# A change to a kernel

A Trainium2 kernel in Tile. Each change is traced through the code before it is run; then its result is given, and at the end why.

## The inputs

From the reference program:

~~~python
D_MODEL = 1024
BATCH = 1
SEQ = 512
DEPTH = 1
CHUNK = 64
HEAD_DIM = 64
D_A = 384
HEADS_A = D_A // HEAD_DIM
D_B = 256
HEADS_B = D_B // HEAD_DIM
D_C = 384
HEADS_C = D_C // HEAD_DIM
D_MIX = D_A + D_B + D_C
IN_COLS = 2 * D_A + 3 * D_B + 2 * D_C
CONV_A_WIDTH = 31
CONV_B_WIDTH = 3
SG_BLOCK = 128
PEER_HEADS = 8
D_KEY = 256
N_KEYS = 128
N_EXPERTS = N_KEYS * N_KEYS
TOPK = 16
PEER_BLOCK = 128
PLE_DIM = 256
EPS = 1e-6
DEPTH_2 = 2
N_A_LAYERS = DEPTH_2 // 2
N_B_LAYERS = DEPTH_2 - N_A_LAYERS
SSM_DIM = D_MODEL
SSM_GROUP_DIM = 16
SSM_GROUPS = SSM_DIM // SSM_GROUP_DIM
SSM_STATE = 64
SSM_CHUNK = 128
N_HEADS = 8
Q_BLOCK = 128
REL_BUCKETS = 32
REL_MAX_EXACT = REL_BUCKETS // 2
REL_MAX_DIST = 128
D_FF = 2816
CONV_WIDTH = 3
NEG_INF = -1e30
_drawn_inputs = setup_inputs
def setup_inputs(seed=0):
    out = dict(first_inputs(seed))
    for name, value in second_inputs(seed + 1).items():
        if name != "x":
            out[name + "_2"] = value
    return out
def setup_inputs(seed=0):
    import zlib
    import numpy as np
    out = dict(_drawn_inputs(seed))
    spreads = {}
    factors = {'ln_a_b': 5.007,
     'ln_c_g': 4.753,
     'ln_c_b': 8.0,
     'g_ffn': 5.452,
     'g_ple': 6.415,
     'ssm_norm_2': 5.335,
     'ssm_lambda_re_2': 64.0,
     'k_norm_2': 9.032,
     'attn_norm_2': 2.739,
     'lambda_k1_2': 4.478,
     'lambda_k2_2': 5.076,
     'ple_norm_2': 5.181,
     'subln_2': 3.206,
     'ffn_conv_b_2': 3.332}
    for name, (base, spread) in spreads.items():
        noise = np.random.default_rng([zlib.crc32(name.encode()), seed]).standard_normal(out[name].shape)
        drawn = base * np.exp(spread * noise) if base else spread * noise
        out[name] = __import__('jax').numpy.asarray(drawn.astype(out[name].dtype))
    for name, factor in factors.items():
        out[name] = (out[name] * factor).astype(out[name].dtype)
    return out
~~~

## The kernel

This version passes the check below. Parts that the changes do not touch are left out, as marked.

~~~python
import heapq
import math
from contextlib import ExitStack
import concourse.bass as bass
import concourse.tile as tile
from concourse import mybir
F32 = mybir.dt.float32
F32R = mybir.dt.float32r
BF16 = mybir.dt.bfloat16
I32 = mybir.dt.int32
U16 = mybir.dt.uint16
AF = mybir.ActivationFunctionType
ALU = mybir.AluOpType
AX = mybir.AxisListType
PSUM = bass.MemoryType.PSUM
DRAM = bass.MemoryType.DRAM
P = 128
T = 512
NB = T // P
KT = 8
# ... lines 21 to 27 left out
class K:
    def __init__(self, tc, I, O, es):
# ... lines 30 to 35 left out
        self.pm = es.enter_context(tc.tile_pool(name="pm", bufs=2, space=PSUM))
        self.px = es.enter_context(tc.tile_pool(name="px", bufs=4, space=PSUM))
        self.dp = es.enter_context(tc.tile_pool(name="dp", bufs=1, space=DRAM))
        self.order, self.n_dma, self.n_prep, self.at = [], 0, 0, 0
        self.now, self.seq, self.queue = 0, 0, []
        self.bg = []
# ... lines 42 to 48 stand in the diff
    RING = 12
    def tmp(self, shape=(P, T), dt=F32, tag="t", bufs=None):
        return self.tp.tile(list(shape), dt, tag="t", name=self.name(tag), bufs=self.RING)
    def stage(self, name):
# ... lines 53 to 62 stand in the diff
        return self.px.tile(list(shape), F32, tag="x", name=self.name(name))
    def later(self, n, f):
        self.seq += 1
        heapq.heappush(self.queue, (self.now + n, self.seq, f))
# ... lines 67 to 73 left out
    def split(self, hi, lo, src, scale=None, lag=1):
        nc = self.nc
        def low():
            if scale is None:
                nc.vector.tensor_tensor(lo, src, hi.bitcast(F32), ALU.subtract)
            else:
                nc.vector.scalar_tensor_tensor(out=lo, in0=src, scalar=scale, in1=hi.bitcast(F32), op0=ALU.mult, op1=ALU.subtract)
        if scale is None:
            nc.scalar.activation(hi, src, AF.Copy)
        else:
            nc.scalar.activation(hi, src, AF.Copy, scale=scale)
# ... lines 85 to 89 left out
    def dma_to(self, i):
        while self.n_dma < min(i, len(self.order)):
# ... lines 92 to 94 left out
            if len(s.src.shape) == 3:
                dst = dst.rearrange("p (a b) -> p a b", a=s.src.shape[1])
            self.nc.sync.dma_start(dst, s.src)
            self.n_dma += 1
    def prep_to(self, i):
        nc = self.nc
        while self.n_prep < min(i, len(self.order)):
# ... lines 102 to 108 left out
            nc.scalar.activation(s.hi, s.raw, AF.Copy)
# ... lines 110 to 119 left out
        t.matmul(ps, wh, xh, start=start, stop=False)
        t.matmul(ps, wl, xh, start=False, stop=False)
        t.matmul(ps, wh, xl, start=False, stop=stop)
    def lin(self, rhs, post, w=T):
        s = self.next_strip()
        assert s.n == len(rhs), (s.n, len(rhs))
        ps = self.mm((P, w))
# ... lines 127 to 136 left out
    def lin2(self, rhs, *posts, first=False):
        n = len(rhs)
        ss = [self.next_strip(), self.next_strip(self.LA - 1)]
        pss = [self.mm() for _ in posts]
# ... lines 141 to 148 left out
        for s, ps, post in zip(ss, pss, posts):
            self.prod(ps, s, rhs, n - 1, n)
            self.done(post, ps)
    def run_bg(self, n):
        self.credit = min(self.credit, 0) + n
        while self.credit > 0 and self.bg:
            cost, f = self.bg.pop(0)
# ... lines 156 to 160 left out
    def norm_begin(self, gains):
        self.acc = self.acc_tile()
        self.xn = [self.ap.tile([P, KT, 2, T], F32R, tag="xn", name=self.name("xn"), bufs=2) for _ in gains]
# ... lines 164 to 178 left out
    def rstd_cols(self, acc, scale):
        nc = self.nc
        ps = self.px_(name="px")
        for b in range(NB):
            nc.tensor.matmul(ps[:, b : b + 1], acc[:, b * P : b * P + P], self.ones[:, 0:1], start=True, stop=True)
        r = self.sp.tile([P, NB], F32, tag="rc", name=self.name("rc"))
        nc.scalar.activation(r, ps[:, 0:NB], AF.Sqrt, scale=scale, bias=self.eps)
        r2 = self.sp.tile([P, NB], F32, tag="rc2", name=self.name("rc2"))
        nc.vector.reciprocal(r2, r)
        return r2
    def bcast_cols(self, r):
        nc = self.nc
        ps = self.px_(name="px")
        for b in range(NB):
            nc.tensor.matmul(ps[:, b * P : b * P + P], r[:, b : b + 1].to_broadcast([P, P]), self.ident, start=True, stop=True)
        o = self.ap.tile([P, T], F32, tag="rstd", name=self.name("rstd"), bufs=2)
        nc.scalar.copy(o, ps)
        return o
    def norm_stat(self, st):
        def cols():
            st["rc"] = self.rstd_cols(self.acc, 1.0 / 1024)
            self.later(1, bcast)
        def bcast():
            st["rstd"] = self.bcast_cols(st["rc"])
        self.later(1, cols)
    def setup(self):
        nc, I = self.nc, self.I
        self.ident = self.cp.tile([P, P], F32, name="ident")
        self.vec = self.cp.tile([P, I["vecs"].shape[1]], F32, name="vec")
# ... lines 208 to 261 left out
    def head_ln(self, y, out):
# ... lines 263 to 273 left out
        def scale(psb):
# ... lines 275 to 281 left out
        ps = self.px_((P, NB, 2), "psv")
# ... lines 283 to 285 left out
        nc.scalar.activation(r, ps, AF.Sqrt, scale=scale, bias=self.eps)
# ... lines 287 to 313 left out
    def mix_in(self, after):
# ... lines 315 to 326 left out
        def scaled(ps, tag, bufs=0):
            t = self.loc(tag=tag, bufs=bufs) if bufs else self.tmp(tag=tag)
            nc.vector.tensor_tensor(t, ps, st["rstd"], ALU.mult)
# ... lines 330 to 362 left out
        def ln_v(j, yn):
            nc.scalar.activation(yn, yn, AF.Identity, scale=self.v("ln_c_g")[:, j : j + 1], bias=self.v("ln_c_b")[:, j : j + 1])
            def turn():
                pt = self.px_((P, NB, P), "pt")
                for b in range(NB):
                    nc.tensor.transpose(pt[:, b, :], yn[:, b * P : b * P + P], self.ident)
                vT = self.loc((P, NB, P), tag="vT", bufs=3)
                nc.scalar.copy(vT, pt)
                st["vT", j] = vT
            self.later(1, turn)
        def p_u(j):
            def f(ps):
                u = scaled(ps, "uu")
                vT = st["vT", j]
                pmx = self.px_((P, NB, P), "pmx")
                for hh in range(2):
                    h = 2 * j + hh
                    o = slice(hh * 64, hh * 64 + 64)
                    for b in range(NB):
# ... lines 382 to 390 left out
        def p_xb(j):
            def f(ps):
# ... lines 393 to 396 left out
                nc.scalar.activation(c, t, AF.Copy, scale=w[:, 2:3])
                def taps():
                    for k in (1, 0):
                        o = 2 - k
                        nc.vector.scalar_tensor_tensor(
                            out=c[:, o:], in0=t[:, : T - o], scalar=w[:, k : k + 1], in1=c[:, o:], op0=ALU.mult, op1=ALU.add
# ... lines 403 to 429 left out
    def residual(self, ks, src, after, late=1, fill=False):
# ... lines 431 to 446 left out
        pss = [self.px_(name="mm") if fill else self.mm() for _ in ss]
        for s, ps in zip(ss, pss):
# ... lines 449 to 453 left out
        for m, (s, ps) in enumerate(zip(ss, pss)):
            prod(ps, s, n - late, n)
            self.done(post(m), ps)
        for m in range(len(ss), 8):
            s, ps = self.next_strip(), self.mm()
# ... lines 459 to 461 left out
    R = 56
    EARLY = 32
    SLOW = 1.6
    RB = 1
    GG = 4
    TC = 32
    HT = 8
    NV = 4
    CV = 4
    TD = T - P
# ... lines 472 to 486 left out
    def plan_peer(self):
        I, R = self.I, self.R
# ... lines 489 to 493 left out
        first += [su[e] for e in ahead[sum(what == "u" for what, _ in self.q_order()) :]]
# ... lines 495 to 497 left out
        late = [s for e, s in enumerate(su) if e not in ahead]
# ... lines 499 to 503 left out
    def peer(self):
        nc, I = self.nc, self.I
        xq = self.rhs(self.xn[0])
        TC, R, TD = self.TC, self.R, self.TD
        NC = TD // TC
        gd = self.dp.tile([NC, P, P, TC], F32, name="gd")
        sd = self.dp.tile([R, P, TD], F32, name="sd")
        xd = self.dp.tile([P, KT, T], F32, name="xd")
        so = self.tc.tile_pool(name="po", bufs=1)
        po = so.__enter__()
        self.first = po.tile([P, 4, P], F32, name="first")
        self.two = po.tile([P, 2, self.EARLY], I32, name="two")
        st = self.tc.tile_pool(name="pk", bufs=1)
# ... lines 517 to 529 stand in the diff
        for i in range(8):
            o = zd[:, 8 * i : 8 * i + 8, :]
            self.bg.insert(2 * i + 1, (0, lambda o=o: nc.gpsimd.dma_start(o, zero.unsqueeze(1).to_broadcast([P, 8, 112]))))
        n = self.ap.tile([P, KT, 2, TD], F32R, tag="xn", name="n", bufs=2)
        nt = self.accs.rearrange("p a b -> p (a b)")
        st_ = {}
        def p_q(m):
# ... lines 537 to 543 stand in the diff
                    nk = self.tmp(tag="nk")
                    nc.vector.tensor_tensor(nk, self.x[:, k, :], st_["rstd"], ALU.mult)
                    self.later(1, lambda: normed(k, nk))
            return f
        def scores(m, q):
            h, s = divmod(m, 2)
            sc = self.px_((P, NB, P), "sc")
            for b in range(NB):
                nc.tensor.matmul(sc[:, b, :], q[:, b * P : b * P + P], sk[:, m, :], start=True, stop=True)
            def top():
                for b in range(NB):
                    self.top16(vals[:, b, h, s, :], idx[:, b, h, s, :], sc[:, b, :], P)
            self.later(1, top)
        def normed(k, nk):
# ... lines 558 to 560 left out
            nc.scalar.activation(ng, nk[:, 0:P], AF.Copy, scale=g)
            def turn():
                pt = self.px_((P, P), "pnt")
                nc.tensor.transpose(pt, ng, self.ident)
                nc.scalar.copy(nt[:, k * P : k * P + P], pt)
            self.later(1, turn)
        nr = self.rhs(n)
        def p_s(e):
            def f(ps):
                g = self.tmp((P, TD), tag="gs")
# ... lines 571 to 573 left out
        self.bg_rate, self.credit = sum(c for c, _ in self.bg) / 8, 0
        self.norm_stat(st_)
        self.lin2(xq, p_q(0), p_q(1))
        done = 0
        for what, i in self.q_order()[2:]:
            if what == "q":
                self.lin(xq, p_q(i))
            else:
                self.lin(nr, p_s(i), w=TD)
# ... lines 583 to 604 stand in the diff
            gx = self.dense(nr, gd, sd, xd, step)
        so.__exit__(None, None, None)
        return gx
    def peer_tail(self, gx, after):
        nc = self.nc
        self.pp, head = {}, None
        for m in range(8):
# ... lines 612 to 615 left out
            ps = self.mm((P, NB, P), "pt")
            c = slice(m * P, m * P + P)
            for b, k in enumerate((7, 0, 1, 2)):
# ... lines 619 to 624 left out
        for _ in head:
            pass
    def top16(self, v, i, src, w):
# ... lines 628 to 630 left out
        t = self.tmp((P, w), tag="mr")
        nc.vector.match_replace(out=t, in_to_replace=v[:, 0:8], in_values=src, imm_value=-3.0e38)
        nc.vector.max(v[:, 8:16], t)
# ... lines 634 to 645 stand in the diff
            items = []
            hs = slice(4 * half, 4 * half + 4)
            def cands():
# ... lines 649 to 654 left out
                nc.vector.tensor_copy(fi, idx[:, b, hs])
                nc.vector.tensor_scalar(out=fi[:, :, 0, :], in0=fi[:, :, 0, :], scalar1=128.0, scalar2=None, op0=ALU.mult)
                for dst, src, eng in ((d["c"], vals[:, b, hs], nc.vector), (d["k"], fi, nc.gpsimd)):
                    for i0, ni, nj, at in self.CAND:
                        o = dst[:, hs, at : at + ni * nj].rearrange("p h (i j) -> p h i j", i=ni)
                        x = src[:, :, 0, i0 : i0 + ni].unsqueeze(3).to_broadcast([P, 4, ni, nj])
                        y = src[:, :, 1, 0:nj].unsqueeze(2).to_broadcast([P, 4, ni, nj])
                        eng.tensor_tensor(o, x, y, ALU.add)
            items.append((1.0, cands))
            def top(h):
                self.top16(d["v"][:, h, :], d["i"][:, h, :], d["c"][:, h, :], NCD)
            items += [(0.6, lambda h=h: top(h)) for h in range(4 * half, 4 * half + 4)]
# ... lines 667 to 673 stand in the diff
                sm = self.sp.tile([P, 8], F32, tag="sm", name=self.name("sm"))
                nc.vector.tensor_reduce(sm, ex, AX.X, ALU.add)
                rs = self.sp.tile([P, 8], F32, tag="rs", name=self.name("rs"))
                nc.vector.reciprocal(rs, sm)
                d["g"] = loc((P, 8, 16), tag="gate") if b else self.first[:, 0, :].rearrange("p (a b) -> p a b", b=16)
                nc.vector.tensor_tensor(d["g"], ex, rs.unsqueeze(2).to_broadcast([P, 8, 16]), ALU.mult)
            sh = [P, 16, NCD]
            def look(h):
                if h < 4 * half + 4:
                    eq = loc((P, 16, NCD), tag="eq", bufs=1 + self.LG)
                    nc.vector.tensor_tensor(
                        eq, d["i"][:, h, :].unsqueeze(2).to_broadcast(sh), iota[:, 0:NCD].unsqueeze(1).to_broadcast(sh), ALU.is_equal
                    )
                    nc.gpsimd.tensor_tensor(eq, eq, d["k"][:, h, :].unsqueeze(1).to_broadcast(sh), ALU.mult)
# ... lines 688 to 691 left out
            if half:
                items += [(0.3, soft)]
            items += [(self.LC, lambda h=h: look(h)) for h in range(4 * half, 4 * half + 4 + self.LG)]
            if not half:
                return items
            items.insert(len(items) - 3, (0.5, soft2))
# ... lines 698 to 707 left out
            def trans():
                pt = self.px_((P, 3, P), "pt")
                nc.tensor.transpose(pt[:, 0, :], d["ef"][:, 0, :], self.ident)
# ... lines 711 to 726 stand in the diff
        n = TD // HT
        def front(i):
            t0 = i * HT
# ... lines 730 to 742 stand in the diff
                    nc.scalar.activation(gh[:, t, :], oh1[:, :, t], AF.Copy, scale=g)
                else:
                    nc.vector.tensor_scalar(out=gh[:, t, :], in0=iota, scalar1=e1, scalar2=g, op0=ALU.is_equal, op1=ALU.mult)
            F[i] = oh2, gh
        def mid(i):
            oh2, gh = F.pop(i)
            M[i] = []
            for q in range(HT // 4):
                pg = self.px_((P, 4, P), "pg")
                for t in range(4 * q, 4 * q + 4):
                    nc.tensor.matmul(pg[:, t % 4, :], oh2[:, t, :], gh[:, t, :], start=True, stop=True)
                M[i].append(pg)
        def back(i):
            for q, pg in enumerate(M.pop(i)):
                c, o = divmod(i * HT + 4 * q, self.TC)
                copy = nc.scalar.copy if q or i % 4 < self.CV else nc.vector.tensor_copy
                copy(gb[:, c % 2, :, o : o + 4].rearrange("p e t -> p t e"), pg)
# ... lines 760 to 763 left out
        def put():
            c, e = pieces.pop(0)
            nc.scalar.dma_start(gd[c, :, e], gb[:, c % 2, e])
# ... lines 767 to 773 stand in the diff
            k = P // HT
            more = nxt[b]
            if b > 1:
                h = rows[: len(rows) * (b - 1) // 2]
                rows = rows[len(h) :]
                z = [(i / max(1, len(more)), x) for i, x in enumerate(more)] + [(i / max(1, len(h)), x) for i, x in enumerate(h)]
                more = [x for _, x in sorted(z, key=lambda t: t[0])]
            for j in range(k):
                i = b * k - k + j
                bg.append((self.FC, lambda i=i: front(i)))
                if i >= 1:
                    bg.append((0.0, lambda i=i: mid(i - 1)))
                if i >= 2:
                    bg.append((0.0, lambda i=i: back(i - 2)))
                m = -(-len(more) // (k - j))
                bg += more[:m]
                more = more[m:]
        bg += [(0.0, lambda: mid(n - 1)), (0.0, lambda: back(n - 2)), (0.0, lambda: back(n - 1)), (0.0, rest)]
        self.bg += bg
    SLOTS = 5
    def first_block(self, nt):
        nc, I = self.nc, self.I
        gate, ei, s, act = (self.first[:, j, :] for j in range(4))
        ei = ei.bitcast(I32)
        rows = I["rows_uv"]
# ... lines 799 to 805 stand in the diff
            nc.vector.scalar_tensor_tensor(out=u, in0=u, scalar=1.0, in1=nt, op0=ALU.mult, op1=ALU.mult, accum_out=s[:, j : j + 1])
        def early(i):
            if i == 0:
                nc.vector.tensor_scalar(out=self.two[:, 0, 0:E], in0=ei[:, 0:E], scalar1=1, scalar2=None, op0=ALU.logical_shift_left)
                nc.vector.tensor_scalar(out=self.two[:, 1, 0:E], in0=self.two[:, 0, 0:E], scalar1=1, scalar2=None, op0=ALU.bitwise_or)
            for j in range(3) if i == 0 else ():
                gather(x[:, j % 4, :], half, self.two[:, 0, j : j + 1])
            if i + 3 < E:
                gather(x[:, (i + 3) % 4, :], half, self.two[:, 0, i + 3 : i + 4])
            dot(i, x[:, i % 4, :])
        def slot(j):
            j %= self.SLOTS
            return pairs[:, j, :] if j < 2 else self.gx[:, 2 * j - 4 : 2 * j - 2, :].rearrange("p a b -> p (a b)")
        def fetch(j):
            if j < E:
# ... lines 821 to 823 left out
        def gated(a, b):
            nc.scalar.activation(act[:, a:b], s[:, a:b], AF.Gelu_apprx_tanh)
        def add(j):
            v, a, acc = slot(j)[:, 8 * P :], act[:, j : j + 1], self.gx[:, 7, :]
            if j == 0:
                nc.vector.tensor_scalar(out=acc, in0=v, scalar1=a, scalar2=None, op0=ALU.mult)
            else:
                nc.vector.scalar_tensor_tensor(out=acc, in0=v, scalar=a, in1=acc, op0=ALU.mult, op1=ALU.add)
        def step(j):
            if j == 0:
                for i in range(k):
                    fetch(i)
# ... lines 836 to 849 stand in the diff
        TC, R, TD, GG = self.TC, self.R, self.TD, self.GG
# ... lines 851 to 862 stand in the diff
        costs, at, to = sum(c for c, _ in items), 0.0, 0
        for it in items:
            at += it[0]
            n = round(np_ * at / costs)
            self.bg += prep[to:n] + [it]
            to = n
        total = sum(c for c, _ in self.bg)
        slow = self.SLOW
        L = self.LEAD
        ahead = {e: i for i, e in enumerate(self.ahead())}
        rates = [1.0 if e + L in ahead or e + L >= P else slow for e in range(P)]
        scale = total / sum(rates[:-4])
        rates = [r * scale for r in rates]
        def load(e):
            if e >= P:
                return
            if e % GG == 0:
                t = self.loc((P, NC, GG, TC), tag="G", bufs=2)
                nc.sync.dma_start(t, gd[:, :, e : e + GG, :].rearrange("c p e t -> p c e t"))
                G[e // GG] = t
            if e in ahead:
                S[e] = self.tmp((P, TD), tag="gs")
                nc.sync.dma_start(S[e], sd[ahead[e]])
        def gated(e, s):
            t = self.tmp((P, TD), tag="ga")
            nc.vector.tensor_tensor(
                t.rearrange("p (c t) -> p c t", t=TC), s.rearrange("p (c t) -> p c t", t=TC), G[e // GG][:, :, e % GG, :], ALU.mult
            )
            a = self.loc((P, 2, TD), F32R, tag="A", bufs=self.LEAD + 1)
            self.split(a[:, 0, :], a[:, 1, :], t, lag=int(e > 1))
            A[e] = a
        def p_s(e):
            def f(ps):
                s = self.tmp((P, TD), tag="gs")
                nc.scalar.activation(s, ps, AF.Gelu_apprx_tanh)
                gated(e, s)
            return f
        def unit_u(e):
            load(e + 4)
            if e in ahead:
                self.prep_to(self.at + 1 + self.LA)
                gated(e, S.pop(e))
            elif e < P:
                self.lin(nr, p_s(e), w=TD)
# ... lines 907 to 911 left out
        for e in range(P):
            unit_u(e + L)
            s, a = self.next_strip(), A.pop(e)
            for b in range(3):
                o = slice(b * P, b * P + P)
                for i, (x, ws) in enumerate(((0, (s.hi, s.lo)), (1, (s.hi,)))):
                    for w in ws:
                        for h in range(2):
                            last = e == P - 1 and x == 1
                            nc.tensor.matmul(pv[2 * b + h], a[:, x, o], w[:, h * T : h * T + T], start=(e == 0 and i == 0 and w is s.hi), stop=last)
            self.tick()
            self.run_bg(rates[e])
            if e == P - 3:
                self.run_bg(100000)
                nc.scalar.dma_start(self.x, xd)
            if e == P - 2:
                self.ple_fetch(0)
        self.run_bg(100000)
        self.drain()
# ... lines 931 to 937 stand in the diff
        p = [Strip(self.I[f"w_pe{i}"][m], KT) for m in range(2)]
        self.order += p[:1] + g[:6] + p[1:] + g[6:]
    def ple_fetch(self, i):
        self.pT = [self.tmp(tag="pT") for _ in range(2)]
        for k in range(2):
            self.nc.scalar.dma_start(self.pT[k], self.I[f"pT{i}"][:, k, :])
    def ple_load(self):
        self.ph = self.st.tile([P, 2, 2, T], F32R, tag="ph", name=self.name("ph"))
# ... lines 946 to 956 left out
    def ple_head(self):
        self.pp = {}
        for _ in self.ple_proj(0):
            pass
    def ple(self, after):
# ... lines 962 to 964 left out
        def gate(m):
            def f(ps):
                t = self.tmp(tag="pt")
                nc.vector.tensor_tensor(t, ps, st["rstd"], ALU.mult)
# ... lines 969 to 975 left out
        self.few = True
        self.norm_stat(st)
        self.lin2(xn, gate(0), gate(1))
        for m in range(2, 6):
            self.lin(xn, gate(m))
        self.few = False
        for _ in self.ple_proj(1):
            pass
        for m in range(6, 8):
            self.lin(xn, gate(m))
        self.drain()
    L = 8
    NCH = T // 8
    def ssm_prep(self):
        nc, I = self.nc, self.I
        QP = 2
# ... lines 992 to 995 left out
        def s(shape=(P, 32), dt=F32):
            n[0] += 1
            return self.loc(shape, dt, tag=f"s{n[0]}")
# ... lines 999 to 1014 left out
        def exps():
            nc.scalar.activation(dt, par[:, 0, :], AF.Exp)
            tt(ld, par[:, 1:3, :], dt.unsqueeze(1).to_broadcast([P, 2, 32]), ALU.mult)
            nc.scalar.activation(mag, ld[:, 0, :], AF.Exp)
# ... lines 1019 to 1036 left out
        def cmul(o, w, a, b):
            sh = [P, 32, w]
            ar, ai = (pw[:, j, :, a : a + 1].to_broadcast(sh) for j in (0, 1))
# ... lines 1040 to 1048 left out
        def powers():
            V.memset(pw[:, 0, :, 0], 1.0)
            V.memset(pw[:, 1, :, 0], 0.0)
            tt(pw[:, :, :, 1], ang, mag.unsqueeze(1).to_broadcast([P, 2, 32]), ALU.mult)
# ... lines 1053 to 1079 left out
        def turns(t, b):
            V.memset(t[:, 0, :, 0], 1.0)
            V.memset(t[:, 1, :, 0], 0.0)
            for i in range(3):
                w = 1 << i
                sh = [P, 32, w]
                ar, ai = (rot[:, j, :, b + i : b + i + 1].to_broadcast(sh) for j in (0, 1))
# ... lines 1087 to 1107 left out
        items = [(0.3, loads), (0.3, exps), (2.5, angles), (2.5, powers), (1.5, reverse), (2.5, factor), (0.5, rotor)]
        items += [(1.2, eighth)] * 3 + [(1.1, lambda i=i: square(i, i + 1)) for i in range(5)]
        items += [(2.0, lambda: turns(lo, 0)), (2.0, lambda: turns(hi, 3))]
        def part(q):
            ps_ = slice(q * QP, (q + 1) * QP)
            d = {}
            sh = [P, QP, 16]
# ... lines 1115 to 1154 left out
            def m2():
                pt = self.px_((P, 2 * QP, P), "m2p")
# ... lines 1157 to 1203 left out
        for q, (_, _, a, b) in enumerate(parts):
# ... lines 1205 to 1237 left out
    def ssm(self, stat, after):
        nc = self.nc
        NCH = self.NCH
        with self.tc.tile_pool(name="ssm", bufs=1) as self.st:
# ... lines 1242 to 1253 left out
                    nc.vector.tensor_tensor(u[m], v(ps), v(st["rstd"]), ALU.mult)
# ... lines 1255 to 1364 left out
    def ffn_order(self):
        at, o = 0, []
        for n, (a, b) in enumerate(self.FT):
# ... lines 1368 to 1378 left out
    def ffn(self, i, ple, after):
# ... lines 1380 to 1383 left out
        def up(m, out):
            w = lambda k: cw[:, k * 44 + m : k * 44 + m + 1]
            def f(ps):
                u = self.tmp(tag="up")
                nc.vector.tensor_tensor(u, ps, st["rstd"], ALU.mult)
                c = self.tmp(tag="uc")
                nc.scalar.activation(c, u, AF.Identity, scale=w(2), bias=cb[:, m : m + 1])
                def taps():
                    for k in (1, 0):
                        o = 2 - k
                        nc.vector.scalar_tensor_tensor(out=c[:, o:], in0=u[:, : T - o], scalar=w(k), in1=c[:, o:], op0=ALU.mult, op1=ALU.add)
# ... lines 1395 to 1397 left out
        def gate(j):
# ... lines 1399 to 1402 left out
        def value(j):
            def f(c):
                nc.vector.tensor_tensor(c, c, st["g", j], ALU.mult)
                h = self.st.tile([P, 2, T], F32R, tag="h", name=self.name("h"), bufs=8)
# ... lines 1407 to 1409 left out
        def add(m, last):
            def f(ps):
                nc.vector.tensor_tensor(self.x[:, m, :], self.x[:, m, :], ps, ALU.add)
                if last:
                    self.later(1, lambda: after(m))
            return f
        self.norm_stat(st)
        for what, j in self.ffn_order():
            if what == "up" and j == 0:
                self.lin2(xn, up(0, gate(0)), up(22, value(0)))
            elif what == "up":
                self.lin(xn, up(j, gate(j)))
# ... lines 1422 to 1447 left out
    def bias_prep(self):
        nc, I = self.nc, self.I
        self.bd = self.dp.tile([8, P, 640], F32, name="biasd")
        rb = self.loc((33, 8), tag="rb")
        oh = self.loc((33, 640), tag="rboh")
        lq = self.loc((P, 4, 64), tag="lq")
        self.nlam = self.cp.tile([P, 1], F32, name="nlam")
        def loads():
            nc.gpsimd.memset(rb, 1e30)
            nc.gpsimd.dma_start(rb[0:32, :], I["rel_bias"])
            nc.gpsimd.tensor_scalar(out=rb[0:32, :], in0=rb[0:32, :], scalar1=-1.0, scalar2=None, op0=ALU.mult)
            nc.gpsimd.dma_start(oh, I["c_buckets"])
            nc.gpsimd.dma_start(lq, I["lam"])
        def head(h):
            o = self.loc((P, 640), tag="rbo", bufs=2)
            for a, b in ((0, 512), (512, 640)):
                ps = self.px_(name="pb")
                nc.tensor.matmul(ps[:, 0 : b - a], rb[:, h : h + 1].to_broadcast([33, P]), oh[:, a:b], start=True, stop=True)
                nc.scalar.copy(o[:, a:b], ps[:, 0 : b - a])
            nc.gpsimd.dma_start(self.bd[h], o)
        def lam():
            pr = self.loc((P, 2, 64), tag="lpr")
            nc.vector.tensor_tensor(pr, lq[:, 0:2], lq[:, 2:4], ALU.mult)
            sm = self.loc((P, 2), tag="lsm")
            nc.vector.tensor_reduce(sm, pr, AX.X, ALU.add)
            nc.scalar.activation(sm, sm, AF.Exp)
            nc.vector.tensor_tensor(self.nlam, sm[:, 1:2], sm[:, 0:1], ALU.subtract)
            nc.vector.tensor_scalar(out=self.nlam, in0=self.nlam, scalar1=-self.LAM_INIT, scalar2=None, op0=ALU.add)
        return [(0.1, loads)] + [(0.1, lambda h=h: head(h)) for h in range(8)] + [(0.1, lam)]
# ... lines 1477 to 1484 left out
    def attn(self, after):
        nc, I = self.nc, self.I
        with self.tc.tile_pool(name="attn", bufs=1) as self.st:
            st = {}
            kn, q = self.loc((P, 8, T), tag="kn"), self.loc((P, 8, T), tag="q")
            vt = self.loc((P, 8, NB, P), tag="vt")
            kv = self.ap.tile([P, KT, 2, T], F32R, tag="xn", name="kv", bufs=2)
            xq, xkv = self.rhs(self.xn[0]), self.rhs(kv)
            g = self.v("kv_norm")
            self.bg = [
# ... lines 1495 to 1500 left out
            def head_of(what, y, m, gain):
                def f(ps):
                    nc.vector.tensor_tensor(y[:, m, :], ps, st["rstd"], ALU.mult)
                    self.later(1, lambda: self.head_rms(y[:, m, :], gain, lambda: self.there.add((what, m))))
                return f
            def value_of(m):
                def f(ps):
                    v = self.tmp(tag="v")
                    nc.vector.tensor_tensor(v, ps, st["rstd"], ALU.mult)
# ... lines 1510 to 1516 stand in the diff
                self.there.add(("v", m))
            self.norm_stat(st)
            blocks = None
            o = self.attn_order()
            self.lin2(xq, *(head_of("q", q, m, qg) for _, m in o[:2]))
            for what, m in o[2:]:
# ... lines 1523 to 1530 left out
                else:
                    if blocks is None:
                        blocks = self.heads(q, kn, vt)
# ... lines 1534 to 1540 stand in the diff
        nc = self.nc
        ou = q
        col = lambda tag, n: self.sp.tile([P, 8, NB, n], F32, tag=tag, name=tag, bufs=1)
        mx, sm, rs, ra, ss = col("mx", 2), col("smx", 2), col("rsx", 2), col("rat", 1), col("ssx", 1)
        po, d = {}, {}
        def bias_of(h):
            src = bass.AP(tensor=self.bd.tensor, offset=self.bd.offset + h * P * 640 + 127, ap=[[639, P], [1, T]])
# ... lines 1548 to 1556 left out
        def bias(h, b, ps):
            n = (b + 1) * P
            d[h, b] = [self.tmp(tag="s") for _ in range(2)]
            for c in range(2):
                nc.vector.tensor_tensor_reduce(
                    out=d[h, b][c][:, 0:n], in0=ps[c][:, 0:n], in1=self.accs[:, h % 2, T - n : T], scale=1.0, scalar=3.0e38,
# ... lines 1563 to 1565 left out
        def soft(h, b):
            n = (b + 1) * P
            for c in range(2):
                s = d[h, b][c][:, 0:n]
                nc.scalar.activation(s, s, AF.Exp, scale=-1.0, bias=mx[:, h, b, c : c + 1], accum_out=sm[:, h, b, c : c + 1])
# ... lines 1571 to 1576 left out
            )
            s0, s1 = d[h, b]
            nc.vector.scalar_tensor_tensor(out=s0[:, 0:n], in0=s1[:, 0:n], scalar=ra[:, h, b, :], in1=s0[:, 0:n], op0=ALU.mult, op1=ALU.add)
            self.later(1, lambda: turn(h, b))
# ... lines 1581 to 1587 stand in the diff
            if b % 2:
                nc.vector.tensor_copy(aT[:, 0:n], pt[:, 0:n])
            else:
                nc.scalar.copy(aT[:, 0:n], pt[:, 0:n])
            self.later(1, lambda: values(h, b, aT))
# ... lines 1593 to 1599 stand in the diff
                self.later(1, lambda: squares(h))
        def squares(h):
            o = ou[:, h, :].rearrange("p (b e) -> p b e", e=P)
            for b in range(NB):
                t = self.tmp((P, P), tag="osq")
                nc.scalar.activation(t, po[h][:, b, :], AF.Square, accum_out=ss[:, h, b, :])
            nc.vector.tensor_copy(o, po.pop(h))
# ... lines 1607 to 1609 left out
        def norms(a, b):
# ... lines 1611 to 1614 left out
            nc.scalar.activation(v, v, AF.Sqrt, scale=1.0 / P, bias=self.eps)
            nc.vector.reciprocal(v, v)
            nc.vector.tensor_tensor(v, v, r0, ALU.mult)
            if a == 0:
                self.oo = self.ap.tile([P, KT, 2, T], F32R, tag="xn", name="oo", bufs=2)
            for h in range(a, b):
                self.later(1 + (h - a) // 2, lambda h=h: scaled(h))
        def scaled(h):
            o = ou[:, h, :].rearrange("p (b e) -> p b e", e=P)
# ... lines 1624 to 1630 stand in the diff
        bias_of(0)
        bias_of(1)
        for h in range(8):
            for b in range(NB):
# ... lines 1635 to 1640 left out
    def norm_final(self, k):
# ... lines 1642 to 1648 left out
        if k == 0:
            nc.scalar.activation(acc2, x, AF.Square, scale=g)
        else:
            sq = self.tmp(tag="sq2")
            nc.scalar.activation(sq, x, AF.Square, scale=g)
            self.later(1, lambda: nc.gpsimd.tensor_tensor(acc2, acc2, sq, ALU.add))
    def stat_final(self, st):
        nc = self.nc
        d = {}
        def cols():
            r1 = self.rstd_cols(self.acc, 1.0 / 1024)
            ps = self.px_(name="px")
            for b in range(NB):
                nc.tensor.matmul(ps[:, b : b + 1], self.acc2[:, b * P : b * P + P], self.ones[:, 0:1], start=True, stop=True)
            v = self.sp.tile([P, NB], F32, tag="fv", name="fv")
            nc.vector.tensor_tensor(v, r1, r1, ALU.mult)
            nc.vector.tensor_tensor(v, v, ps[:, 0:NB], ALU.mult)
            nc.scalar.activation(v, v, AF.Sqrt, scale=1.0 / 1024, bias=self.eps)
            r2 = self.sp.tile([P, NB], F32, tag="fr", name="fr")
# ... lines 1668 to 1671 left out
        def bcast():
            r1, r2 = d["r"]
            st["rstd"] = self.bcast_cols(r2)
            d["x"] = self.bcast_cols(r1)
            for k in range(KT):
                self.later(2 + k, lambda k=k: scale(k))
        def scale(k):
# ... lines 1679 to 1682 left out
    def run(self):
# ... lines 1684 to 1686 left out
        def norm_into(*gains, lag=1):
            def after(m):
                if m == 0:
                    self.norm_begin(list(gains))
# ... lines 1691 to 1719 left out
def pack_vecs(inputs):
    import numpy as np
    cols, at = [], 0
    def put(name, a):
        nonlocal at
        VECS[name] = (at, a.shape[1])
        cols.append(a)
        at += a.shape[1]
    def feat(a):
        return np.asarray(a).reshape(-1, P).T
# ... lines 1730 to 1736 left out
    for l in range(2):
        put(f"ffn_cw{l}", np.asarray(inputs["ffn_conv_w_2"])[l].reshape(3 * 44, P).T)
        put(f"ffn_cb{l}", np.asarray(inputs["ffn_conv_b_2"])[l].reshape(44, P).T)
# ... lines 1740 to 1751 left out
def strips(w):
    import numpy as np
    k, m = w.shape
    return np.ascontiguousarray(w.reshape(k // P, P, m // P, P).transpose(2, 1, 0, 3).reshape(m // P, P, k))
def fm(a):
    import numpy as np
    return np.ascontiguousarray(a.reshape(a.shape[0], -1, P).transpose(2, 1, 0))
def host(inputs):
    import numpy as np
    i = {k: np.asarray(v) for k, v in inputs.items()}
    A = {"vecs": pack_vecs(i), "c_ident": np.eye(P, dtype=np.float32)}
    A["xT"] = fm(i["x"][0])
    for n in ("w_in", "w_out"):
        A[n] = strips(i[n][0])
# ... lines 1766 to 1771 left out
    for j, (p, pe, pg) in enumerate([(i["p"][0], i["w_pe"][0], i["w_pg"][0])] + [(i["p_2"][l], i["ple_w_proj_2"][l], i["ple_w_gate_2"][l]) for l in (0, 1)]):
# ... lines 1773 to 1777 left out
    def gp(a):
        a = a.reshape((32, 2, 64) + a.shape[2:])
        return np.moveaxis(a, 0, 2).reshape((P, 32) + a.shape[3:])
# ... lines 1781 to 1803 left out
    A = host(inputs)
# ... lines 1805 to 1813 left out
~~~

## The check

Each version is built for the chip and then run in the instruction-level simulator with its race detector on. The run must end, and the outputs must be finite and agree with the reference within bounds. A version can fail by a data race, a semaphore race, a deadlock, NaN or inf, wrong values, a read of memory that it has not written, or a refusal by the build. The simulator fills memory that was never written with NaN and refuses most reads of bytes that still belong to an earlier tile. Tile gives a tile its slot at its first write; tiles of one tag take their slots in the order in which the code first writes them, while other ready work may be reordered; a deadlock over slots is found when the kernel is built.

## Change 1, to the kernel above

~~~diff
--- before.py
+++ after.py
@@ -42,7 +42,7 @@
         self.bg_rate = self.credit = 0
         self.uid = 0
         self.accs, self.acc_at = self.ap.tile([P, 2, T], F32, tag="accs", name="accs", bufs=1), 1
-        self.mm_tags, self.mm_at, self.few = ("mma", "mmb"), 0, False
+        self.mm_tags, self.mm_at, self.few = self.ALL, 0, False
     def name(self, s):
         self.uid += 1
         return f"{s}_{self.uid}"
@@ -53,10 +53,12 @@
         return self.tc.tile_pool(name=name, bufs=1)
     def loc(self, shape=(P, T), dt=F32, tag="l", bufs=1):
         return self.st.tile(list(shape), dt, tag=tag, name=self.name(tag), bufs=bufs)
+    ALL, BUT_C = ("mma", "mmb", "mma", "mmc"), ("mma", "mma", "mmb")
     def mm(self, shape=(P, T), name="mm"):
         self.mm_at += 1
-        tag = self.mm_tags[self.mm_at % len(self.mm_tags)]
-        return self.pm.tile(list(shape), F32, tag=tag, name=self.name(name), bufs=2)
+        return self.bank(self.mm_tags[self.mm_at % len(self.mm_tags)], shape, name)
+    def bank(self, tag, shape=(P, T), name="mm"):
+        return self.pm.tile(list(shape), F32, tag=tag, name=self.name(name), bufs=2 if tag == "mma" else 1)
     def px_(self, shape=(P, T), name="px"):
         if self.few:
             return self.mm(shape, name)
@@ -517,13 +519,15 @@
         self.st = self.pk = st.__enter__()
         iota = self.loc((P, P), tag="iota")
         nc.scalar.dma_start(iota, I["c_iota"])
+        iotaP = self.bank("mmc", (P, P), "held")
+        self.mm_tags = self.BUT_C
         vals = self.loc((P, NB, 8, 2, 16), tag="vals")
         idx = self.loc((P, NB, 8, 2, 16), U16, tag="idx")
         sq = self.tc.tile_pool(name="pq", bufs=1)
         self.st = sq.__enter__()
         sk = self.loc((P, 16, P), tag="sk")
         nc.scalar.dma_start(sk, I["skT"])
-        self.bg = self.bias_prep()
+        self.bg = self.bias_prep() + [(0.1, lambda: nc.scalar.copy(iotaP, iota))]
         zero = self.loc((P, 112), tag="zero")
         nc.gpsimd.memset(zero, 0.0)
         zd = self.m1d.rearrange("g c t m -> (g c t) m").rearrange("(p b) m -> p b m", p=P)[:, :, 0:112]
@@ -537,7 +541,7 @@
             h, s = divmod(m, 2)
             def f(ps):
                 q = self.tmp(tag="q")
-                nc.vector.tensor_tensor(q, ps, st_["rstd"], ALU.mult)
+                nc.scalar.copy(q, ps)
                 self.later(1, lambda: scores(m, q))
                 if m < KT:
                     k = m
@@ -583,22 +587,22 @@
                 done += 1
             if (what, i) == ("q", 11):
                 self.run_bg(1000)
-                part = self.plan_choice(vals, idx, iota)
+                part = self.plan_choice(vals, idx, iotaP, st_["rc"])
                 self.bg += part(1, 0)
                 self.bg_rate, self.credit = sum(c for c, _ in self.bg) / 8, 0
         self.run_bg(1000)
         sq.__exit__(None, None, None)
         sg = self.tc.tile_pool(name="pg", bufs=1)
         self.st = sg.__enter__()
-        nc.scalar.dma_start(xd, self.x)
         early, step = self.first_block(nt)
-        self.plan_gates(part, iota, gd, early)
+        self.plan_gates(part, iota, iotaP, gd, early)
         self.bg_rate, self.credit = sum(c for c, _ in self.bg) / (R - done - self.RB), 0
         for e in range(done, R):
             self.lin(nr, p_s(e), w=TD)
         self.bg_rate = 0
         self.drain()
         self.run_bg(100000)
+        self.mm_tags = self.ALL
         sg.__exit__(None, None, None)
         st.__exit__(None, None, None)
         with self.tc.tile_pool(name="pd", bufs=1) as self.st:
@@ -634,12 +638,12 @@
         nc.vector.max_index(i[:, 8:16], v[:, 8:16], t)
     CAND = [(0, 1, 16, 0), (1, 1, 8, 16), (2, 1, 5, 24), (3, 1, 4, 29), (4, 1, 3, 33), (5, 3, 2, 36), (8, 8, 1, 42)]
     NCAND = 50
-    def plan_choice(self, vals, idx, iota):
+    def plan_choice(self, vals, idx, iota, rc):
         nc = self.nc
         NCD, TD = self.NCAND, self.TD
         pk = self.pk
         loc = lambda shape, dt=F32, tag="l", bufs=1: pk.tile(list(shape), dt, tag=tag, name=self.name(tag), bufs=bufs)
-        self.eT = e1B, e1T, e2T, gT = [loc((P, TD), dt, tag=t) for dt, t in ((BF16, "e1B"), (F32, "e1T"), (F32, "e2T"), (F32, "gT"))]
+        self.eT = e1T, e2T, gT = [loc((P, TD), tag=t) for t in ("e1T", "e2T", "gT")]
         state = {}
         def part(b, half):
             d = state.setdefault(b, {})
@@ -667,7 +671,7 @@
             def soft():
                 ex = self.tmp((P, 8, 16), tag="ex")
                 nc.vector.tensor_tensor(ex, d["v"], d["v"][:, :, 0:1].to_broadcast([P, 8, 16]), ALU.subtract)
-                nc.scalar.activation(ex, ex, AF.Exp)
+                nc.scalar.activation(ex, ex, AF.Exp, scale=rc[:, b : b + 1])
                 d["ex"] = ex
             def soft2():
                 ex = d["ex"]
@@ -711,16 +715,15 @@
                 nc.tensor.transpose(pt[:, 1, :], d["ef"][:, 1, :], self.ident)
                 nc.tensor.transpose(pt[:, 2, :], d["g"].rearrange("p a b -> p (a b)"), self.ident)
                 o = slice(b * P - P, b * P)
-                for j, t in ((0, e1B), (0, e1T), (1, e2T), (2, gT)):
+                for j, t in enumerate((e1T, e2T, gT)):
                     nc.scalar.copy(t[:, o], pt[:, j, :])
             return items + [(self.IC if b == 1 else 0.8, ints)] + ([(0.3, trans)] if b else [])
         return part
-    def plan_gates(self, part, iota, gd, step):
+    def plan_gates(self, part, iota, iotaP, gd, step):
         nc = self.nc
         HT, TD = self.HT, self.TD
         A = HT - self.NV
-        iotaE = A and self.loc((P, P, A), BF16, tag="iotaE")
-        e1B, e1T, e2T, gT = self.eT
+        e1T, e2T, gT = self.eT
         gb = self.ap.tile([P, 2, P, self.TC], F32, tag="xn", name="gb", bufs=2)
         choose = lambda b: part(b, 0) + part(b, 1)
         F, M, pieces = {}, {}, []
@@ -730,13 +733,14 @@
             sh = [P, HT, P]
             oh2 = self.loc((P, HT, P), tag="oh2", bufs=2)
             nc.vector.tensor_tensor(
-                oh2, e2T[:, t0 : t0 + HT].unsqueeze(2).to_broadcast(sh), iota.unsqueeze(1).to_broadcast(sh), ALU.is_equal
+                oh2, e2T[:, t0 : t0 + HT].unsqueeze(2).to_broadcast(sh), iotaP.unsqueeze(1).to_broadcast(sh), ALU.is_equal
             )
             gh = self.loc((P, HT, P), tag="gh", bufs=2)
             A = HT - self.NV
             if A:
                 oh1 = self.loc((P, P, A), BF16, tag="oh1", bufs=2)
-                nc.vector.tensor_tensor(oh1, e1B[:, t0 : t0 + A].unsqueeze(1).to_broadcast([P, P, A]), iotaE, ALU.is_equal)
+                sh1 = [P, P, A]
+                nc.vector.tensor_tensor(oh1, e1T[:, t0 : t0 + A].unsqueeze(1).to_broadcast(sh1), iotaP.unsqueeze(2).to_broadcast(sh1), ALU.is_equal)
             for t in range(HT):
                 e1, g = e1T[:, t0 + t : t0 + t + 1], gT[:, t0 + t : t0 + t + 1]
                 if t < A:
@@ -767,7 +771,7 @@
         def rest():
             while pieces:
                 put()
-        bg = [(1.0, lambda: nc.vector.tensor_copy(iotaE, iota.unsqueeze(2).to_broadcast([P, P, A])))][: min(A, 1)] + part(1, 1)
+        bg = part(1, 1)
         nxt = {1: choose(0) + choose(2), 2: choose(3), 3: []} if self.EARLY else {1: choose(2), 2: choose(3), 3: choose(0)}
         rows = [(1.2, lambda i=i: step(i)) for i in range(self.EARLY)]
         for b in range(1, NB):
@@ -799,7 +803,7 @@
         half = rows.rearrange("e (h d) -> (e h) d", h=2)
         x = self.x.rearrange("p (a b) t -> p a (b t)", b=2)
         pairs = self.x.rearrange("p (a b) t -> p a (b t)", b=4)
-        E, k = self.EARLY, self.SLOTS - 1
+        E, k = self.EARLY, self.SLOTS - 2
         def gather(dst, src, j):
             nc.gpsimd.indirect_dma_start(out=dst, out_offset=None, in_=src, in_offset=bass.IndirectOffsetOnAxis(ap=j, axis=0))
         def dot(j, u):
@@ -836,14 +840,15 @@
                 if E:
                     gated(0, E)
                     nc.vector.tensor_tensor(act[:, 0:E], act[:, 0:E], gate[:, 0:E], ALU.mult)
-            if j:
-                add(j - 1)
+            if j > 1:
+                add(j - 2)
             if j + k < P:
                 fetch(j + k)
+            if E < j <= P:
+                gated(j - 1, j)
+                nc.scalar.activation(act[:, j - 1 : j], act[:, j - 1 : j], AF.Copy, scale=gate[:, j - 1 : j])
             if E <= j < P:
                 dot(j, slot(j)[:, 0 : 8 * P])
-                gated(j, j + 1)
-                nc.scalar.activation(act[:, j : j + 1], act[:, j : j + 1], AF.Copy, scale=gate[:, j : j + 1])
         return early, step
     def dense(self, nr, gd, sd, xd, step):
         nc = self.nc
@@ -851,12 +856,11 @@
         NC = TD // TC
         A, G, S = {}, {}, {}
         pv = [self.px_(name="pv") for _ in range(4)]
-        self.mm_tags = ("mmb",)
-        pv += [self.mm(name="pv") for _ in range(2)]
+        pv += [self.bank(tag, name="pv") for tag in ("mmb", "mmc")]
         self.mm_tags, self.few = ("mma",), True
         gx = self.gx = self.ap.tile([P, 8, 8 * P], F32, tag="xn", name="gx", bufs=2)
         E = self.EARLY
-        items = [(1.2 if j < E or j == P else 2.4, lambda j=j: step(j)) for j in range(P + 1)]
+        items = [(1.2 if j < E or j >= P else 2.4, lambda j=j: step(j)) for j in range(P + 2)]
         prep = self.ssm_prep()
         np_ = len(prep)
         self.bg = []
@@ -931,7 +935,7 @@
         for b in range(3):
             nc.scalar.copy(gx[:, b, 0:T], pv[2 * b])
             nc.vector.tensor_copy(gx[:, b, T:], pv[2 * b + 1])
-        self.mm_tags, self.few = ("mma", "mmb"), False
+        self.mm_tags, self.few = self.ALL, False
         return gx
     def plan_ple(self, i):
         g = [Strip(self.I[f"w_pg{i}"][m], KT) for m in range(8)]
@@ -1510,7 +1514,7 @@
                     self.later(1, lambda: by_token(m, v))
                 return f
             def by_token(m, v):
-                pt = self.pm.tile([P, NB, P], F32, tag="mma", name=self.name("vt"), bufs=2)
+                pt = self.bank("mma", (P, NB, P), "vt")
                 for b in range(NB):
                     nc.tensor.transpose(pt[:, b, :], v[:, b * P : b * P + P], self.ident)
                 nc.scalar.copy(vt[:, m], pt)
@@ -1534,7 +1538,7 @@
                         self.mm_tags = ("mma",)
                     for _ in range(m):
                         next(blocks)
-            self.mm_tags = ("mma", "mmb")
+            self.mm_tags = self.ALL
             a, b = self.GROUPS[-1]
             self.residual(list(range(8)), lambda: self.oo, after, late=b - a, fill=True)
     def heads(self, q, kn, vt):
@@ -1581,7 +1585,7 @@
         def turn(h, b):
             n = (b + 1) * P
             s0 = d.pop((h, b))[0]
-            pt = self.pm.tile([P, T], F32, tag="mma", name=self.name("pt"), bufs=2)
+            pt = self.bank("mma", name="pt")
             for k in range(b + 1):
                 nc.tensor.transpose(pt[:, k * P : k * P + P], s0[:, k * P : k * P + P], self.ident)
             aT = self.tmp(tag="aT")
@@ -1593,7 +1597,7 @@
         def values(h, b, aT):
             assert ("v", h) in self.there
             if b == 0:
-                po[h] = self.pm.tile([P, NB, P], F32, tag="mmb", name=self.name("po"), bufs=2)
+                po[h] = self.bank("mmc" if h % 2 else "mmb", (P, NB, P), "po")
             for k in range(b + 1):
                 nc.tensor.matmul(po[h][:, b, :], aT[:, k * P : k * P + P], vt[:, h, k, :], start=(k == 0), stop=(k == b))
             if b == NB - 1:
@@ -1624,7 +1628,7 @@
             nc.vector.tensor_tensor(o, o, ss[:, h, :, :].to_broadcast([P, NB, P]), ALU.mult)
             self.later(1, lambda: back(h, o))
         def back(h, o):
-            pt = self.pm.tile([P, T], F32, tag="mma", name=self.name("pt"), bufs=2)
+            pt = self.bank("mma", name="pt")
             for b in range(NB):
                 nc.tensor.transpose(pt[:, b * P : b * P + P], o[:, b, :], self.ident)
             self.split(self.oo[:, h, 0, :], self.oo[:, h, 1, :], pt, self.sub, lag=0)
~~~

### Trace

1. Hunks in order.
   - `mm_tags`: now `ALL = ("mma","mmb","mma","mmc")`.
   - `bank()`: mma has 2 buffers, mmb 1, mmc 1, all in `pm`.
   - `peer` setup: `iotaP` takes mmc, `BUT_C` drops mmc, and a copy of `iota` joins `self.bg`.
   - `p_q`: `q` becomes a plain copy of `ps`.
   - Middle of `peer`: `plan_choice` gets `iotaP` and `st_["rc"]`. `nc.scalar.dma_start(xd, self.x)` is deleted. `ALL` is restored afterwards.
   - `plan_choice`: e1B goes, and `soft` scales by `rc[:, b : b + 1]`.
   - `plan_gates`: iotaE goes, and oh2 and oh1 compare against `iotaP`.
   - `first_block`: `k` is SLOTS-2, add runs two steps behind, and gated one behind.
   - `dense`: pv takes mmb and mmc, with P+2 steps.
   - Attention: `bank` calls replace `pm.tile`, and `po` alternates mmb and mmc.

2. PSUM space. Before, mma 2 + mmb 2 + px 4 = 8 banks. After, 2 + 1 + 1 + 4 = 8. The Trainium skill's PSUM page gives 8 banks per partition, so the total still fits.

3. Rotation. With `ALL`, four consecutive `mm()` calls take mma, mmb, mma, mmc in some rotation, so each slot recurs after four calls, as with two tags of two buffers. With `BUT_C` the trips are mma, mma, mmb, and each slot recurs after three. The queries and the 56 `p_s` calls have one live `ps` each plus a deferred post, and `lin2` has two. Does a consumer wait on a later matmul in the same slot? The changed `q` post is a copy of `ps` alone. The `nk` branch waits on rstd, whose tiles come from `px_` while `few` is false. No cycle appears.

4. `iotaP` lifetime. Its writer is `nc.scalar.copy(iotaP, iota)` in `self.bg`, and `iota` is loaded before it by DMA. Are there reads before the write? `plan_choice` is called after `self.run_bg(1000)` at `("q", 11)`, which empties the list, so the copy is traced first. Nobody else takes mmc until `self.mm_tags = self.ALL`, after `run_bg(100000)`, and the next mmc tile is a pv in `dense`. That pv waits for the last one-hot read. This closes.

5. Operands of the one-hots. `look` compares `d["i"]` (SBUF) with `iotaP` (PSUM). oh2 compares e2T with `iotaP`, and oh1 compares e1T with `iotaP.unsqueeze(2)`. The PSUM page allows a VectorE instruction one PSUM tensor input, and each has exactly one. The `nc.gpsimd.tensor_tensor` lines use eq and `d["k"]`, not `iotaP`. `front` still takes `in0=iota` from SBUF. The output oh1 is BF16 in SBUF and holds 0 or 1, so it stays exact. These are legal.

6. Unnormalised `q`. Scores now lack the positive factor rstd of their token. `rstd_cols` puts token b*128+p at `[p, b]`, and `sc[:, b, :]` also has the token on its partition. Top-16 order per token survives a positive factor. Both halves share that factor, so `d["v"]` is the old sum divided by rstd. `Exp` with `scale=rc[:, b : b + 1]` restores v minus max. `st["rc"]` is assigned by `cols`, one tick after `norm_stat`, long before query 11. Its tag rc2 gets another tile only at the next norm. The values agree, apart from rounding near ties.

7. `first_block`. Slot reuse: at step j the code runs `add(j - 2)` and then `fetch(j + 3)`, and (j+3) mod 5 equals (j-2) mod 5, so the reader of that slot is traced before its writer.
   - Step 0 fetches 0, 1, 2, then 3.
   - Step 33 (E = 32) adds 31, whose act came from `gated(0, E)`, fetches 36, gates 32 (dot done at step 32), and does dot 33.
   - Step 34 adds 32, whose act came at step 33.
   - Step 128 adds 126 and gates 127; step 129 adds 127.

   The item range P+2 includes step 129, so every row is added once.

8. The deleted line: `nc.scalar.dma_start(xd, self.x)`. The tile is created by `xd = self.dp.tile([P, KT, T], F32, name="xd")`. It is passed to `self.dense(nr, gd, sd, xd, step)`, which still issues `nc.scalar.dma_start(self.x, xd)` at `e == P - 3`. Does another line write `xd` under that name first?
   - No added line names it.
   - In `peer`, the unseen lines are 558-560 in `normed` and 571-573 in `p_s`. The first three must supply `g`, `ng` and the fill of `n`. The next three must supply the gelu into `g`, the store to `sd` and `return f`.
   - In `dense`, the unseen lines come after `self.x` has become scratch, so a save there would come too late to hold the residual.

   No printed line writes `xd`.

9. Is the save needed? `first_block` views `self.x` as `x` and `pairs` and gathers expert rows into both: `gather(x[:, j % 4, :], half, ...)`. The residual stream is therefore overwritten from the first early gather. At e = 125 the load from `xd` should bring it back, and it brings back DRAM bytes that nothing wrote. The whole [128, 8, 512] range is unwritten, on every schedule.

10. Remaining places. In `dense`, pv uses 4 px + mmb + mmc, and the drains copy `pv[2*b]` and `pv[2*b+1]` for b = 0..2, so all six are read. In attention, `po` of even heads uses mmb and of odd heads mmc, the same two-deep alternation as before, and `squares` releases each one. The `trans` loop gives j = 0, 1, 2 to e1T, e2T, gT, matching the transposes of `ef[0]`, `ef[1]` and the gate. Nothing else fails.

11. Weighing. The bank regrouping, score scaling and shifted step schedule close. The fault that stands is the lost save of the residual: the reload at `e == P - 3` reads `xd`, a tile without a writer. It is certain and independent of scheduling. It would be met as a read of never-written memory. If that read were let through, the simulator's NaN fill would carry it into `self.x` and the outputs. The forecast is a read of unwritten memory, with NaN as the second possibility.

Verdict before the run: it reads memory that it has not written, or goes out of bounds (chance of passing: 4 in 100).

### Result

The version produced NaN or inf.

~~~text
NonfiniteError: xd_1473 has 524288 nan elements, 100%
~~~

## Trying a fix

Steps 8 and 9 found this fault: `xd_1473` is the DRAM tile `xd`, and 524288 is its whole 128 × 8 × 512 extent, hence 100% NaN. A repair must save `self.x` before the gathers of `first_block` overwrite it; the deleted line's old place does that.

~~~diff
--- before.py
+++ after.py
@@ -595,4 +595,5 @@
         sg = self.tc.tile_pool(name="pg", bufs=1)
         self.st = sg.__enter__()
+        nc.scalar.dma_start(xd, self.x)
         early, step = self.first_block(nt)
         self.plan_gates(part, iota, iotaP, gd, early)
~~~

The save is traced before any gather writes the views of `self.x`, so Tile makes those gathers wait for its read, and the load at `e == P - 3` waits for its write. It takes no new slot or bank. The remaining risk is a second fault behind the NaN, in the shifted steps, the scaled `Exp` or the PSUM tags; their counts and order close on the printed lines, so a pass is likely. Chance of passing: 88 in 100.

The patched version passed the check.

The run confirms that the restored save is enough for the check; the patched version was not run on a chip. The patch cures the fault: `xd` again holds the residual before the gathers overwrite `self.x`. It gives up only the deletion of that line, and keeps the regrouped banks, the unnormalised `q` and the shifted steps. Those hunks passed together; none was tested alone.

## Why change 1 failed

The rule comes from the stated checker facts: memory never written holds NaN, so a tile that is loaded needs a writer on the way to that load. Before the change, the save ahead of `self.first_block(nt)` gave `xd` that writer while `self.x` still held the residual. On a chip, by the code, the reload would put whatever that DRAM held into `self.x`, giving wrong results there (not run).

The trace in hindsight. The fault was foreseen, but the kind of failure ranked first was not the one reported. Steps 8 and 9 decided it.

Step 11 is false in "It would be met as a read of never-written memory": the check met it as `NonfiniteError`, the case that the step put second.

Step 8 guessed at left-out lines ("must supply the gelu into `g`, the store to `sd`"); the wholly NaN tile bears out that no hidden line had written `xd`. The patched version keeps the bank regrouping, the unnormalised `q` and the shifted steps, so the conclusions of steps 2 to 7 and 10 agree with its pass in the simulator.

To carry over. When a change deletes a line that fills a tile, look for later reads of that tile; for each that remains, confirm that another line fills it first with the contents that the read needs. Where the line saved a buffer that is reused as scratch, the other save must also come before the first overwrite.
